# A change to a kernel

A Trainium2 kernel in raw Bass. Each change is traced through the code before it is run; then its result is given, and at the end why.

## The inputs

From the reference program:

~~~python
D_MODEL = 1024
BATCH = 1
SEQ = 256
DEPTH = 1
HG_HEADS = 4
HG_KDIM = 128
HG_VDIM = 128
HG_KWIDTH = HG_HEADS * HG_KDIM
HG_WIDTH = HG_HEADS * HG_VDIM
DA_HEADS = 4
DA_HEAD_DIM = 64
DA_WIDTH = DA_HEADS * 2 * DA_HEAD_DIM
MIX_WIDTH = HG_WIDTH + DA_WIDTH
IN_SIZES = (HG_KWIDTH, HG_KWIDTH, HG_WIDTH, HG_WIDTH, DA_WIDTH, DA_WIDTH, DA_WIDTH)
IN_WIDTH = sum(IN_SIZES)
D_FF = -(-8 * D_MODEL // (3 * 256)) * 256
CHUNK = 64
Q_BLOCK = 128
EPS = 1e-6
N_MOD = 6
GLA_HEADS = 4
GLA_DK = 128
GLA_DV = 256
GLA_QK = GLA_HEADS * GLA_DK
GLA_V = GLA_HEADS * GLA_DV
GLA_GATE_RANK = 16
GLA_GATE_TEMP = 16.0
RET_HEADS = 4
RET_DK = 256
RET_DV = 512
RET_QK = RET_HEADS * RET_DK
RET_V = RET_HEADS * RET_DV
ROPE_BASE = 10000.0
IN_SPLITS = (GLA_QK, GLA_QK, GLA_V, GLA_V, GLA_GATE_RANK, RET_QK, RET_QK, RET_V, RET_V, D_MODEL, D_MODEL)
D_IN = sum(IN_SPLITS)
N_GROUPS = 4
EXPERTS_PER_GROUP = 8
N_EXPERTS = N_GROUPS * EXPERTS_PER_GROUP
TOP_K_IN_GROUP = 2
EXPERT_HIDDEN = 512
def setup_inputs(seed=0):
    out = dict(first_inputs(seed))
    for name, value in second_inputs(seed + 1).items():
        if name != "x":
            out[name + "_2"] = value
    return out
def setup_inputs(seed=0):
    import zlib
    import numpy as np
    out = dict(_drawn_inputs(seed))
    spreads = {}
    factors = {'hgrn_gnorm_w': 3.169,
     'diff_lambda_k1': 5.668,
     'diff_lambda_q2': 5.68,
     'diff_subln_w': 7.13,
     'norm2_w': 5.772,
     'gla_norm_w_2': 11.398,
     'ret_norm_w_2': 11.847,
     'router_group_b_2': 9.086,
     'norm_ffn_w_2': 3.438,
     'router_expert_b_2': 8.0}
    for name, (base, spread) in spreads.items():
        noise = np.random.default_rng([zlib.crc32(name.encode()), seed]).standard_normal(out[name].shape)
        drawn = base * np.exp(spread * noise) if base else spread * noise
        out[name] = __import__('jax').numpy.asarray(drawn.astype(out[name].dtype))
    for name, factor in factors.items():
        out[name] = (out[name] * factor).astype(out[name].dtype)
    return out
~~~

## The kernel

This version passes the check below. Parts that the changes do not touch are left out, as marked.

~~~python
import numpy as np
from contextlib import ExitStack
import concourse.bass as bass
from concourse import mybir
from concourse.alu_op_type import AluOpType as ALU
F32 = mybir.dt.float32
F32R = mybir.dt.float32r
I32 = mybir.dt.int32
U32 = mybir.dt.uint32
ACT = mybir.ActivationFunctionType
AXX = mybir.AxisListType.X
P = 128
T = 256
TT = T // P
D = 1024
KC = D // P
EPS = 1e-6
HEADS = 4
# ... lines 19 to 29 left out
ARENA = 23824
LAMBDA_INIT = 0.2
# ... lines 32 to 38 stand in the diff
    def wait_ge(self, sem, value):
        if value > self.met.get(sem.num, 0):
            self.eng.wait_ge(sem, value)
            self.met[sem.num] = value
class Gemm:
    def __init__(self, name, src, xbase, kc=KC, cols=512, tok=False, parts=1, part=0, xo=0, step=1, evac="a"):
        self.name, self.src, self.xbase, self.kc, self.cols, self.tok = name, src, xbase, kc, cols, tok
        self.parts, self.part, self.xo, self.step, self.evac = parts, part, xo, step, evac
        self.per = UNIT // cols
        self.nu = kc // self.per
        self.nb = TT if tok else (cols + 255) // 256
        rows = SLOT // cols * P
        self.pieces = [src[r:min(r + rows, kc * P), :].rearrange("(k p) n -> p k n", p=P)
                       for r in range(0, kc * P, rows)]
        self.unit0 = self.load0 = 0
        self.banks, self.freed = [], []
# ... lines 55 to 70 left out
def run(steps):
    for _ in steps:
        pass
def build(nc, a, out):
    ctx = ExitStack()
    with ctx:
        def sem(name):
            return ctx.enter_context(nc.semaphore(name))
        def sb(name, shape, dt=F32, ctx=ctx):
            return ctx.enter_context(nc.sbuf_tensor(name, shape, dt))
        arena = sb("arena", [P, ARENA])
        class Region:
            def __init__(self, start=0):
                self.at = start
            def take(self, shape, dt=F32):
                n = int(np.prod(shape[1:]))
                v = arena[0:shape[0], self.at:self.at + n]
                self.at += n
                assert self.at <= ARENA, self.at
                if dt != F32:
                    v = v.bitcast(dt)
                if len(shape) == 3:
                    v = v.rearrange("p (a b) -> p a b", a=shape[1])
                elif len(shape) == 4:
                    v = v.rearrange("p (a b c) -> p a b c", a=shape[1], b=shape[2])
                return v
        base_slots = sb("weights", [P, RING, SLOT])
        ident = sb("ident", [P, P])
        ones = sb("ones", [P, P])
        pcol = sb("pcol", [P, P])
        hT = sb("hT", [P, KC, T])
        modc = sb("modc", [P, 48])
        scl = sb("scl", [P, 16])
        lamrow = sb("lamrow", [1, 4, 64])
        lams = sb("lams", [1, 8])
# ... lines 106 to 110 left out
        small = sb("small", [P, 64])
        c32 = sb("c32", [P, KC, 32])
        fold = sb("fold", [P, 1])
        rstd = sb("rstd", [P, T])
        r1 = sb("r1", [P, T])
        epsc = sb("epsc", [P, 1])
        eps2 = sb("eps2", [P, 1])
        split_memory = ctx.enter_context(ExitStack())
        XH = sb("XH", [P, KC, T], F32R, ctx=split_memory)
        XL = sb("XL", [P, KC, T], F32R, ctx=split_memory)
        WHL = sb("WHL", [P, UNITS, 2, UNIT], F32R, ctx=split_memory)
        bank = [ctx.enter_context(nc.psum_tensor(f"bank{i}", [P, 512], F32)) for i in range(8)]
# ... lines 123 to 131 stand in the diff
        hf = b1.take([P, HEADS, T])
        hg = hf
        aq, ak = (b1.take([P, HEADS, T]) for _ in range(2))
        av = b1.take([P, TT, 512])
        mixT = b1.take([P, KC, T])
        distc = b1.take([P, 384])
        class Gated:
            def __init__(self, sems, base, where, q, k, v, b, dv, escale, oT):
# ... lines 140 to 165 left out
        HG = Gated(gated_sems, gated_base[0], hst, hq, hk, hv, hb, P, 1.0, mixT)
# ... lines 167 to 211 left out
        ss = b5.take([P, 8])
# ... lines 213 to 244 left out
        neglam, subs = small[:, 28:29], small[:, 29:30]
        l0 = pcol[:, ROWS["lb0"]:ROWS["lb0"] + 4]
        l1 = pcol[:, ROWS["lb1"]:ROWS["lb1"] + 4]
        fin8 = pcol[:, ROWS["fin1"]:ROWS["fin1"] + 8]
        mix8 = pcol[:, ROWS["mixn"]:ROWS["mixn"] + 8]
# ... lines 250 to 256 stand in the diff
        for i, c0 in enumerate(range(0, FF, 512)):
            n = min(512, FF - c0)
            G += [Gemm(f"fg{i}", a["w_ffn_gate"][0][:, c0:c0 + n], 16, cols=n),
                  Gemm(f"fu{i}", a["w_ffn_up"][0][:, c0:c0 + n], 16, cols=n, evac="v")]
        for part, (k0, kn) in enumerate([(0, 8), (8, 8), (16, 6)]):
# ... lines 262 to 276 left out
        by = {g.name: g for g in G}
        class Signals:
            pass
        S = Signals()
        S.res = sem("residual")
        S_ev = {"a": sem("evacuated_by_act"), "v": sem("evacuated_by_dve")}
        units, nbank, nev = [], 0, {"a": 0, "v": 0, "r": 0}
        for g in G:
# ... lines 285 to 291 left out
            if g.part == g.parts - 1:
                for i in range(g.nb):
                    if g.evac == "r":
                        g.freed.append((S.res, nev["r"] + 2))
                        nev["r"] += 2
# ... lines 297 to 303 stand in the diff
        s_slot = [sem(f"slot{i}_loaded") for i in range(RING)]
        for name in order:
            for i in range(len(by[name].pieces) if name in by else 2):
                slot_of[name, i] = (nload % RING, 16 * (nload // RING + 1))
                nload += 1
        def in_slot(name, i, kc, cols):
            return base_slots[:, slot_of[name, i][0], 0:kc * cols].rearrange("p (k n) -> p k n", k=kc)
        def landed(name, i):
            s, n = slot_of[name, i]
            return s_slot[s], n
        def unit_weights(g, u):
            kc = g.pieces[u // 2].shape[1]
# ... lines 316 to 332 left out
        S.w_hi, S.w_lo, S.mm = sem("weights_hi"), sem("weights_lo"), sem("unit_multiplied")
        S.x_hi, S.x_lo = sem("x_hi"), sem("x_lo")
        S.d_ident, S.d_x, S.d_rows, S.d_lam = sem("d_ident"), sem("d_x"), sem("d_rows"), sem("d_lam")
# ... lines 336 to 347 stand in the diff
         S.da_d) = diff_sems
        S.hg_n, S.hg_g = sem("hg_normed"), sem("hg_gated")
        S.wm = sem("norm_weights")
        S.r1, S.rs2 = sem("first_norm_sum"), sem("second_norm_sum")
        S.u2, S.fin_a, S.fin_v, S.fin = (sem("first_norm_" + n) for n in ("u", "rms", "rstd", "out"))
        S.zz, S.z, S.dec_a, S.dec_v, S.gb = (sem("gla_" + n) for n in (
            "gate_pe", "gate", "decay_act", "decay_dve", "decay_sum"))
        S.oGn = sem("gla_normed")
        S.rot_v, S.rot_a, S.rot_o = (sem("rotary_" + n) for n in ("dve", "act", "pool"))
# ... lines 357 to 364 left out
        S.g_done = sem("gate_done")
        S.merged, S.xt2, S.xt2c = sem("merged"), sem("h_turned"), sem("h_tokens")
        S.ssq = sem("token_squares")
        S.rn_v, S.rn_a, S.uT, S.uTc, S.lg, S.lgc, S.lgt, S.rt, S.rp, S.posc, S.ex_a, S.ex_b = (
            sem("route_" + n) for n in ("norm_dve", "norm_act", "u_turned", "u_features", "logits", "logits_copy",
                                        "logits_turned", "dve", "places", "place_copy", "exp_group", "exp_second"))
        S.m_slots, S.m_ch, S.m_xa, S.m_xv, S.m_gu, S.m_h1, S.m_h2, S.m_wt, S.m_wc, S.m_cb, S.m_ht, S.m_hc, S.m_dn, S.m_yv, S.m_ya = (
            sem("moe_" + n) for n in ("slots", "chosen", "x_act", "x_dve", "gate_up", "gate", "hidden", "weights_turned",
                                      "weights_copy", "combined", "hidden_turned", "hidden_copy", "down", "y_dve", "y_act"))
        S.ov_v, S.ov_p = sem("over_dve"), sem("over_pe")
        S.acc = sem("moe_added")
        def tensor(e):
            w = Waits(e)
            free = {}
            def clear(b):
                if b in free:
                    w.wait_ge(*free[b])
            def spin(b, n):
                clear(b)
                for _ in range(n):
                    e.matmul(bank[b][:, 0:P], ident[:, :], ident[:, :], start=True, stop=True)
            def norm_sums(i):
                clear(4)
                for k in range(KC):
                    w.wait_ge(S.consts, 1)
                    w.wait_ge(S.sq, KC * i + k + 1)
                    ins = e.matmul(bank[4][:, 0:T], ones[:, :], scratch[:, k, :], start=k == 0, stop=k == KC - 1,
# ... lines 392 to 416 stand in the diff
                    yield
            def gemm(name, before=None):
                g = by[name]
# ... lines 420 to 450 left out
            def gated(L, ready, values_ready):
                yield
                n = 0
                for li, m in enumerate(LEVELS):
# ... lines 455 to 458 left out
                    else:
                        w.wait_ge(*L.at(L.kmul, li))
                        w.wait_ge(*L.at(L.qmul, li))
                        _, Q, K = L.lev[li % 2]
# ... lines 463 to 498 left out
            def diff():
                for step in range(HEADS + 3):
# ... lines 501 to 530 left out
                    for h in {HEADS: (0, 1), HEADS + 1: (2,), HEADS + 2: (3,)}.get(step, ()):
                        clear(6)
                        w.wait_ge(S.da_q, h + 1)
                        e.matmul(bank[6][:, 0:T], ones[:, :], aq[:, h, :], start=True, stop=True).then_inc(S.da_ss, 1)
                        free[6] = (S.da_r, h + 1)
                    yield
            def third_sums(ks):
                for k in ks:
# ... lines 539 to 545 stand in the diff
                    ins.then_inc(S.ss, 1)
                    free[4], free[5] = (S.r1, 1), (S.rs2, 1)
# ... lines 548 to 601 left out
            def combine(p):
                w.wait_ge(S.m_wc, p + 1)
                for n in range(2):
                    w.wait_ge(S.m_ya if n else S.m_yv, p + 1)
                    for j in range(TT):
                        b = 2 * j + n
                        if p == 0:
# ... lines 609 to 644 stand in the diff
            for part in range(3):
                run(gemm(f"dn{part}_0"))
                run(gemm(f"dn{part}_1", (lambda: third_sums(range(4))) if part == 2 else None))
# ... lines 648 to 762 left out
        def scalar(e):
            w = Waits(e)
            split = [0]
            def split_to(n):
                for U in range(split[0], min(n, len(units))):
                    g, u = units[U]
                    w.wait_ge(*landed(g.name, u // 2))
                    if U >= UNITS:
                        w.wait_ge(S.mm, U - UNITS + 1)
                    e.activation(unit_halves(U)[0], unit_weights(g, u), ACT.Copy).then_inc(S.w_hi, 1)
                    split[0] = U + 1
            def gemm(name, evac=None, before=None):
                g = by[name]
                split_to(g.unit0 + 2)
                for u in range(g.nu):
                    U = g.unit0 + u
                    split_to(U + 3 if u == g.nu - 1 else min(U + 3, g.unit0 + g.nu))
                    if u == g.nu // 2 - 1:
                        yield
                if before is not None:
                    before()
                if evac is not None:
                    evac(g)
                yield
            def to_features(dst, base=0, func=ACT.Copy, scale=1.0, after=()):
                def evac(g):
                    for s in after:
                        w.wait_ge(*s)
                    for i, b in enumerate(g.banks):
                        n = min(2, g.cols // P - 2 * i)
                        w.wait_ge(S.mm, g.unit0 + g.nu)
                        e.activation(dst[:, base + 2 * i:base + 2 * i + n, :],
                                     bank[b][:, 0:n * T].rearrange("p (c t) -> p c t", c=n), func,
                                     scale=scale).then_inc(S_ev["a"], 1)
                return evac
# ... lines 798 to 812 left out
            def split_x(idx, k, src, after, shift=None):
                w.wait_ge(*after)
                if x_last(idx):
                    w.wait_ge(S.mm, x_last(idx))
                if shift is None:
                    e.activation(XH[:, k, :], src, ACT.Copy).then_inc(S.x_hi, 1)
                else:
                    e.activation(XH[:, k, :], src, ACT.Identity, bias=shift).then_inc(S.x_hi, 1)
# ... lines 821 to 823 left out
            def norm_rms(i, after):
                w.wait_ge(S.consts, 2)
                e.activation(small[:, 40:41], epsc[:, 0:1], ACT.Sqrt).then_inc(S.sqrt_table, 1)
                for k in range(KC):
                    squares(i, k, after(k))
                w.wait_ge(S.ss, i + 1)
                e.activation(rstd[:, :], bank[4][:, 0:T], ACT.Sqrt, bias=epsc[:, 0:1],
# ... lines 831 to 840 stand in the diff
                    yield
            def gated(L):
                def decay(li):
                    E = L.lev[li % 2][0]
                    w.wait_ge(*L.at(L.sub, L.subs_done(li)))
                    e.activation(E, E, ACT.Exp, scale=L.escale).then_inc(L.exp, 1)
# ... lines 847 to 923 left out
            def retention(lane):
                r = R[lane]
                b0, b1_ = 4 + 2 * lane, 5 + 2 * lane
                for i, h in enumerate(range(lane, HEADS, 2)):
# ... lines 928 to 943 left out
                    e.activation(mean[lane], bank[b0][:, 0:T], ACT.Sqrt, bias=epsc[:, 0:1],
                                 scale=1.0 / 512).then_inc(r.rms, 1)
# ... lines 946 to 953 left out
            def evac_res(c):
                def evac(g):
                    for j, b in enumerate(g.banks):
                        w.wait_ge(*g.freed[j])
                        e.activation(utok[:, j, c * 512:(c + 1) * 512], xtok2[:, j, c * 512:(c + 1) * 512], ACT.Square,
                                     accum_out=ss[:, 2 * j + c:2 * j + c + 1]).then_inc(S.ssq, 1)
                return evac
            def chosen(g):
                for q in (0, 2):
                    w.wait_ge(S.m_ch, 4 * g + q + 1)
# ... lines 964 to 996 stand in the diff
                  (0, ada(range(4, 10))), (-1, gated(HG)), (4, diff()))
# ... lines 998 to 1005 stand in the diff
                    yield from gemm(f"fu{i}", before=(lambda: split_hid(0, 8)) if i == 5 else None)
            weave([gate_up()], (4, ada(range(10, 12))))
            for part, (k0, kn) in enumerate([(0, 8), (8, 8), (16, 6)]):
                if part:
                    split_hid(k0, kn)
# ... lines 1011 to 1017 stand in the diff
            e.activation(rstd[:, :], rstd[:, :], ACT.Sqrt, bias=eps2[:, 0:1], scale=1.0 / D).then_inc(S.rms, 1)
            for k in range(KC):
                split_x(46 + k, k, scratch[:, k, :], (S.u2, k + 1))
            def evac_gd(g):
                w.wait_ge(S.mm, g.unit0 + g.nu)
                e.activation(gd, bank[g.banks[0]][0:16, 0:T], ACT.Copy).then_inc(S_ev["a"], 1)
            run(gemm("gd", evac_gd))
            run(gemm("gq", to_features(gq, scale=float(P) ** -0.5)))
            for h in range(HEADS):
# ... lines 1027 to 1029 left out
                e.activation(z[:, h, :], bank[6 + h // 2][:, h % 2 * T:(h % 2 + 1) * T], ACT.Identity,
                             bias=col("gkb", h)).then_inc(S.z, 1)
# ... lines 1032 to 1104 left out
        def vector(e):
            w = Waits(e)
            split = [0]
            def split_to(n):
                for U in range(split[0], min(n, len(units))):
                    g, u = units[U]
                    hi, lo = unit_halves(U)
                    w.wait_ge(S.w_hi, U + 1)
                    e.tensor_tensor(lo, unit_weights(g, u), hi, ALU.subtract).then_inc(S.w_lo, 1)
                    split[0] = U + 1
            def gemm(name, evac=None, before=None):
                g = by[name]
                split_to(g.unit0 + 2)
                for u in range(g.nu):
                    U = g.unit0 + u
                    split_to(U + 3 if u == g.nu - 1 else min(U + 3, g.unit0 + g.nu))
                    if u == g.nu // 2 - 1:
                        yield
                if before is not None:
                    before()
                if evac is not None:
                    evac(g)
                yield
            def split_x(idx, k, src, shift=None):
                w.wait_ge(S.x_hi, idx + 1)
                if shift is None:
                    e.tensor_tensor(XL[:, k, :], src, XH[:, k, :], ALU.subtract).then_inc(S.x_lo, 1)
                else:
                    e.scalar_tensor_tensor(out=XL[:, k, :], in0=src, scalar=shift, in1=XH[:, k, :], op0=ALU.add,
                                           op1=ALU.subtract).then_inc(S.x_lo, 1)
            def norm_rstd(i):
                w.wait_ge(S.rms, i + 1)
# ... lines 1137 to 1143 stand in the diff
                                               scalar=scl[:, weight + k:weight + k + 1], in1=rstd[:, :],
# ... lines 1145 to 1153 stand in the diff
                    modulation(n)
                    yield
            def gated(L, ready):
                n = [0]
                def decayed(li):
# ... lines 1159 to 1165 left out
                    b, half = L.b, m // 2
# ... lines 1167 to 1222 left out
                e.tensor_scalar(subs, col("subln"), 1.0 - LAMBDA_INIT, None, ALU.mult).then_inc(S.subs, 1)
# ... lines 1224 to 1455 left out
            e.memset(ones[:, :], 1.0).then_inc(S.consts, 1)
            e.memset(epsc[:, :], EPS).then_inc(S.consts, 1)
            e.memset(eps2[:, :], EPS * EPS).then_inc(S.consts, 1)
            e.memset(fold[:, :], 0.0).then_inc(S.consts, 1)
            w.wait_ge(S.consts, 4)
# ... lines 1461 to 1517 stand in the diff
                                ALU.add).then_inc(S.gate_v, 1)
            w.wait_ge(S.gate_v, 4)
            e.tensor_scalar(hf, hf, 1e-18, None, ALU.max).then_inc(S.gate_v, 1)
            w.wait_ge(S.gate_v, 5)
            e.tensor_scalar(hk, hf, -1.0, 1.0, ALU.mult, ALU.add).then_inc(S.gate_v, 1)
            w.wait_ge(S.gate_a, 1)
# ... lines 1524 to 1532 stand in the diff
                                   op1=ALU.mult).then_inc(S.scl, 1)
# ... lines 1534 to 1541 stand in the diff
                    yield from gemm(f"fu{i}", times_gate(4 * i), before=(lambda: split_hid(0, 8)) if i == 5 else None)
            weave([gate_up()], (5, ada(range(10, 12))))
            e.tensor_tensor(wmix[:, 0, :], fin8, mix8, ALU.mult).then_inc(S.wm, 1)
            e.tensor_tensor(wmix[:, 1, :], fin8, fin8, ALU.mult).then_inc(S.wm, 1)
            for part, (k0, kn) in enumerate([(0, 8), (8, 8), (16, 6)]):
                if part:
                    split_hid(k0, kn)
                for c in range(2):
                    run(gemm(f"dn{part}_{c}", residual(40, 4 * c) if part == 2 else None,
                             before=(lambda: weighed_squares(range(4))) if part == 2 and c else None))
            weighed_squares(range(4, KC))
# ... lines 1553 to 1560 stand in the diff
                                           in1=rstd[:, :], op0=ALU.mult, op1=ALU.mult).then_inc(S.u2, 1)
                if k >= 2:
                    split_x(46 + k - 2, k - 2, scratch[:, k - 2, :])
# ... lines 1564 to 1569 left out
                e.scalar_tensor_tensor(out=oG[:, c::2, :], in0=oG[:, c::2, :], scalar=col("glan", c), in1=GL.rs,
                                       op0=ALU.mult, op1=ALU.mult).then_inc(S.oGn, 1)
# ... lines 1572 to 1746 left out
        def gpsimd(e):
            w = Waits(e)
            def gated(L, after):
# ... lines 1750 to 1756 left out
                def keys(li):
                    m = LEVELS[li]
                    E, _, K = L.lev[li % 2]
# ... lines 1760 to 1773 left out
            def rotate():
# ... lines 1775 to 1778 left out
                w.wait_ge(*by["rk1"].freed[1])
                for i, x in enumerate((rq, rk)):
# ... lines 1781 to 1783 left out
                    yield
# ... lines 1785 to 1790 stand in the diff
            e.dma_start(masks, a["masks"].bitcast(U32)[:, 0:len(LEVELS) - 1, :]).then_inc(S.d_masks, 16)
            e.dma_start(distc, a["dist"]).then_inc(S.d_masks, 16)
            run(gated(HG, []))
# ... lines 1794 to 1816 left out
            e.dma_start(iota, a["iota"]).then_inc(S.d_late, 16)
# ... lines 1818 to 1826 stand in the diff
                    for i, src in enumerate(g.pieces):
# ... lines 1828 to 1830 left out
                        e.dma_start(in_slot(name, i, src.shape[1], g.cols), src).then_inc(s_slot[s], 16)
                        free[s] = (S.w_lo, g.unit0 + min(2 * i + 2, g.nu))
                else:
                    n = int(name[3:])
                    for i in range(2):
                        s = slot_of[name, i][0]
                        if s in free:
# ... lines 1838 to 1844 stand in the diff
                    for half in range(2):
                        for s_ in range(2):
                            x = moe_load(p, wi, half, s_)
                            src = a[f"expert_w_{name}_2"][0, 2 * p + s_].rearrange("(p k) n -> p k n", p=P)
# ... lines 1849 to 1872 left out
        def moe_released(x):
# ... lines 1874 to 1876 left out
            half, s_ = divmod(rest - 8, 2)
            return S.m_dn, 8 * p + 4 * half + 2 + s_ + 1
        def picked(g):
            return 16 * g if g else 8
# ... lines 1881 to 1887 stand in the diff
                                 ("fin1", a["final_norm_w"].rearrange("(o n) -> o n", o=1), 8),
# ... lines 1889 to 1897 stand in the diff
            block.sync(sync)
# ... lines 1899 to 1908 left out
        with nc.If(n_over > 0):
            with nc.Fori(0, NE) as ex:
                ws = []
                for i, (name, kc, cols) in enumerate((("gate", KC, HID), ("up", KC, HID), ("down", 4, D))):
# ... lines 1913 to 1915 left out
                    src = a[f"expert_w_{name}_2"][0, bass.ds(ex, 1)].rearrange(rows, p=P)
# ... lines 1917 to 1975 left out
    rest, parts = 2 * np.pi, []
    for bits in (9, 11):
        scale = 2.0 ** (bits - 3)
        part = np.floor(rest * scale * 2.0 ** (0 if not parts else 9)) / (scale * 2.0 ** (0 if not parts else 9))
# ... lines 1980 to 1997 left out
        r1 = t - s
# ... lines 1999 to 2017 left out
~~~

## The check

Each version is built for the chip and then run in the instruction-level simulator with its race detector on. The run must end, and the outputs must be finite and agree with the reference within bounds. A version can fail by a data race, a semaphore race, a deadlock, NaN or inf, wrong values, a read of memory that it has not written, or a refusal by the build. The simulator fills memory that was never written with NaN and refuses most reads of bytes that still belong to an earlier tile.

## Change 1, to the kernel above

~~~diff
--- before.py
+++ after.py
@@ -32,7 +32,8 @@
 SPAN = [(0, P), (P, 384)]
 MAGIC = 12582912.0
 ROWS = dict(b_ada=0, norm1=48, norm2=56, mixn=64, ffnn=72, fin1=80, lb0=88, lb1=92, gn=96,
-            subln=97, gkb=98, glan=102, retn=104, c=120)
+            subln=97, gkb=98, glan=102, retn=104)
+NROWS = 120
 class Waits:
     def __init__(self, eng):
         self.eng, self.met = eng, {}
@@ -123,9 +124,11 @@
         early = Region()
         prow = early.take([P, P])
         xtok = early.take([P, TT, D])
+        crow = early.take([KC, P])
+        xsq = early.take([P, D])
         scratch = Region(ARENA - 1024 - KC * T).take([P, KC, T])
         mrow = [Region(ARENA - 1024 + 512 * i).take([P, 512]) for i in range(2)]
-        xmod = Region(P).take([P, KC, T])
+        diag = r1[:, :].rearrange("p (j t) -> p j t", j=TT)
         b1 = Region()
         hq, hk, hb = (b1.take([P, HEADS, T]) for _ in range(3))
         hv = b1.take([P, TT, 512])
@@ -250,7 +253,9 @@
         w2 = a["w_in_2"][0]
         win = lambda i: a["w_in"][0][:, i * 512:(i + 1) * 512]
         GG, RQ, RK, RV, RG, MA, MB = 2048, 3088, 4112, 5136, 7184, 9232, 10256
-        G = [Gemm("hf", win(1), 0), Gemm("hq", win(0), 0), Gemm("aq", win(4), 0), Gemm("ak", win(5), 0),
+        half = lambda name, i, part: Gemm(f"{name}{part}", win(i)[part * 512:(part + 1) * 512, :], 0, kc=4, parts=2, part=part,
+                                          xo=4 * part)
+        G = [half("hf", 1, 0), half("hq", 0, 0), half("hf", 1, 1), half("hq", 0, 1), Gemm("aq", win(4), 0), Gemm("ak", win(5), 0),
              Gemm("av", win(6), 0, tok=True), Gemm("hv", win(2), 0, tok=True), Gemm("hg", win(3), 0),
              Gemm("wo0", a["w_out"][0][0:512, :], 8, kc=4, cols=D, parts=2, part=0),
              Gemm("wo1", a["w_out"][0][512:D, :], 8, kc=4, cols=D, parts=2, part=1, xo=4, evac="r")]
@@ -297,7 +302,8 @@
                     else:
                         nev[g.evac] += 1
                         g.freed.append((S_ev[g.evac], nev[g.evac]))
-        order = (["ada0", "ada1", "ada2", "ada3", "hf", "hq", "aq", "ada4", "ada5", "ak", "ada6", "ada7", "av",
+        ADA = [0, 2, 1] + list(range(3, 12))
+        order = (["ada0", "ada2", "hf0", "hq0", "ada1", "ada3", "hf1", "hq1", "aq", "ada4", "ada5", "ak", "ada6", "ada7", "av",
                   "ada8", "ada9", "hv", "hg", "wo0", "wo1", "fg0", "fu0", "fg1", "ada10", "ada11"]
                  + [g.name for g in G[by["fu1"].unit0 and G.index(by["fu1"]):]])
         slot_of, nload = {}, 0
@@ -336,12 +342,14 @@
         S.d_masks, S.d_gup, S.d_rotary, S.d_late = sem("d_masks"), sem("d_gup"), sem("d_rotary"), sem("d_late")
         LATE = 11 * 16
         S.consts, S.rows_T, S.pcol, S.cT = sem("consts"), sem("rows_T"), sem("pcol"), sem("cT")
-        S.xT, S.hT_a, S.hT_v = sem("xT"), sem("hT_by_act"), sem("hT_by_dve")
-        S.ada_p, S.ada_a, S.mod, S.xn = (sem(n) for n in ("ada_pe", "ada_act", "ada_mod", "x_normed"))
+        S.xT, S.hT_v = sem("xT"), sem("hT")
+        S.ada_s, S.ada_a, S.ada_t, S.mod = (sem(n) for n in ("ada_sums", "ada_rows", "ada_turned", "ada_mod"))
+        S.x_a, S.x_v, S.x_p = (sem("start_by_" + n) for n in ("act", "dve", "pe"))
+        X_SQUARES, X_RMS, X_RSTD, X_BOUNDS, X_LAMBDA = 2, 3, 4, 5, 6
         S.sqrt_table, S.sq, S.sqw, S.ss, S.rms, S.rstd, S.nrm = (sem("norm_" + n) for n in (
             "table", "squares", "weighed_squares", "sums", "rms", "rstd", "scaled"))
-        S.scl, S.lb_v, S.lb_a, S.lam_v, S.lam_a, S.lam_p, S.chain = (sem(n) for n in (
-            "scl", "bounds_dve", "bounds_act", "lambda_dve", "lambda_act", "lambda_pe", "chain"))
+        S.scl, S.lb_v, S.lam_v, S.lam_p, S.chain = (sem(n) for n in (
+            "scl", "bounds_dve", "lambda_dve", "lambda_pe", "chain"))
         S.gate_v, S.gate_a, S.hb = sem("forget_dve"), sem("forget_act"), sem("forget_sum")
         S.subs = sem("subln_scaled")
         (S.da_s, S.da_b, S.da_m, S.da_e, S.da_n, S.da_w, S.da_t, S.da_c, S.da_v, S.da_o, S.da_q, S.da_ss, S.da_r,
@@ -392,25 +400,25 @@
                                    skip_group_check=True)
                 ins.then_inc(S.ss, 1)
                 free[4] = (S.rms, i + 1)
-            def ada_sum(n):
-                b = 6 + n % 2
+            def ada_sum(i):
+                b = 6 + i % 2
                 clear(b)
                 w.wait_ge(S.cT, 1)
                 for r in range(2):
-                    w.wait_ge(*landed(f"ada{n}", r))
+                    w.wait_ge(*landed(f"ada{ADA[i]}", r))
                     for q in range(4):
                         ins = e.matmul(bank[b][32 * q:32 * q + 32, :], c32[:, 4 * r + q, :],
-                                       in_slot(f"ada{n}", r, 4, 512)[:, q, :], start=r == 0, stop=r == 1)
-                ins.then_inc(S.ada_p, 1)
-            def ada_turn(n):
-                b = 6 + n % 2
+                                       in_slot(f"ada{ADA[i]}", r, 4, 512)[:, q, :], start=r == 0, stop=r == 1)
+                ins.then_inc(S.ada_s, 1)
+            def ada_turn(i):
+                b = 6 + i % 2
                 w.wait_ge(S.consts, 5)
-                w.wait_ge(S.ada_a, n + 1)
+                w.wait_ge(S.ada_a, i + 1)
                 for c in range(4):
-                    ins = e.matmul(bank[b][:, c:c + 1], mrow[n % 2][:, c * P:(c + 1) * P], fold[:, :], start=True,
+                    ins = e.matmul(bank[b][:, c:c + 1], mrow[i % 2][:, c * P:(c + 1) * P], fold[:, :], start=True,
                                    stop=True)
-                ins.then_inc(S.ada_p, 1)
-                free[b] = (S.mod, n + 1)
+                ins.then_inc(S.ada_t, 1)
+                free[b] = (S.mod, i + 1)
             def ada(step, ns):
                 for n in ns:
                     step(n)
@@ -539,7 +547,7 @@
                     for i, x in enumerate((scratch, sq2)):
                         if k == 0:
                             clear(4 + i)
-                        w.wait_ge(S.sqw if i else S.sq, k + 1 if i else 2 * KC + k + 1)
+                        w.wait_ge(S.sqw if i else S.sq, k + 1 if i else KC + k + 1)
                         ins = e.matmul(bank[4 + i][:, 0:T], ones[:, :], x[:, k, :], start=k == 0, stop=k == KC - 1,
                                        skip_group_check=True)
                 if k == KC - 1:
@@ -609,36 +617,52 @@
                             clear(b)
                         e.matmul(bank[b][:, :], wpT[p % 2][:, j * P:(j + 1) * P], yo[p % 2][:, n * 512:(n + 1) * 512],
                                  start=p == 0, stop=p == NPAIR - 1, skip_group_check=True).then_inc(S.m_cb, 1)
-            w.wait_ge(S.d_ident, 16)
-            w.wait_ge(S.d_x, 16)
-            for k in range(KC):
-                b = 4 + k % 4
-                clear(b)
-                for j in range(TT):
-                    ins = e.transpose(bank[b][:, j * P:(j + 1) * P], xtok[:, j, k * P:(k + 1) * P], ident[:, :])
-                ins.then_inc(S.xT, 1)
-                free[b] = (S.hT_v if k % 2 else S.hT_a, k // 2 + 1)
-            w.wait_ge(S.d_rows, 14 * 16)
-            e.transpose(bank[0][:, 0:P], prow, ident[:, :]).then_inc(S.rows_T, 1)
+            w.wait_ge(S.d_ident, 32)
+            e.transpose(bank[2][:, 0:KC], crow, ident[0:KC, 0:KC]).then_inc(S.rows_T, 1)
+            free[2] = (S.cT, 1)
+            for j in range(TT):
+                w.wait_ge(S.d_x, 16 * (j + 1))
+                for half in range(2):
+                    b = 4 + 2 * j + half
+                    for k in range(4):
+                        ins = e.transpose(bank[b][:, k * P:(k + 1) * P], xtok[:, j, (4 * half + k) * P:(4 * half + k + 1) * P],
+                                          ident[:, :])
+                    ins.then_inc(S.xT, 1)
+                    free[b] = (S.hT_v, 2 * j + half + 1)
+            w.wait_ge(S.d_rows, 3 * 16)
+            w.wait_ge(S.d_lam, 14 * 16)
+            e.transpose(bank[0][:, 0:NROWS], prow[0:NROWS, :], ident[0:NROWS, 0:NROWS]).then_inc(S.rows_T, 1)
             free[0] = (S.pcol, 1)
-            norm_sums(0)
-            for n in range(4):
-                ada_sum(n)
-                if n == 1:
-                    clear(5)
-                    w.wait_ge(S.lam_v, 4)
-                    e.matmul(bank[5][:, 0:1], ones[0:1, :], lams[0:1, 5:6], start=True, stop=True).then_inc(S.lam_p, 1)
-                    free[5] = (S.lam_v, 5)
-                ada_turn(n)
-            spin(3, 8)
-            run(gemm("hf"))
-            run(gemm("hq"))
+            w.wait_ge(S.consts, 1)
+            for j in range(TT):
+                w.wait_ge(S.x_v, 2 + j)
+                ins = e.matmul(bank[1][:, j * P:(j + 1) * P], ones[:, :], diag[:, j, :], start=True, stop=True)
+            ins.then_inc(S.x_p, 1)
+            free[1] = (S.x_a, X_RSTD)
+            for i in range(2):
+                ada_sum(i)
+                ada_turn(i)
+            w.wait_ge(S.lam_v, 4)
+            e.matmul(bank[3][:, 0:1], ones[0:1, :], lams[0:1, 5:6], start=True, stop=True).then_inc(S.lam_p, 1)
+            free[3] = (S.lam_v, 5)
+            spin(0, 4)
+            run(gemm("hf0"))
+            hq0 = gemm("hq0")
+            next(hq0)
+            ada_sum(2)
+            run(hq0)
+            ada_turn(2)
+            ada_sum(3)
+            ada_turn(3)
+            spin(4, 10)
+            run(gemm("hf1"))
+            run(gemm("hq1"))
             weave([gemm(n) for n in ("aq", "ak", "av", "hv", "hg", "wo0")],
                   (0, ada(ada_sum, range(4, 10))),
-                  (-1, gated(HG, [(S.hb, 1), by["hq"].freed[1]], by["hv"].freed[1])),
+                  (-1, gated(HG, [(S.hb, 1), by["hq1"].freed[1]], by["hv"].freed[1])),
                   (0, ada(ada_turn, range(4, 10))), (4, diff()))
             run(gemm("wo1"))
-            norm_sums(1)
+            norm_sums(0)
             spin(5, 14)
             weave([gemm(f"f{x}{i}") for i in range(6) for x in "gu"], (5, ada(ada_turn, range(10, 12))),
                   (4, ada(ada_sum, range(10, 12))))
@@ -831,10 +855,10 @@
                              scale=1.0 / D).then_inc(S.rms, 1)
             def norm_split(i, base, shift):
                 for k in range(KC):
-                    split_x(base + k, k, scratch[:, k, :], (S.nrm, KC * (i - 1) + k + 1), modc[:, shift + k:shift + k + 1])
-            def ada_row(n):
-                w.wait_ge(S.ada_p, 2 * n + 1)
-                e.activation(mrow[n % 2], bank[6 + n % 2][:, :], ACT.Copy).then_inc(S.ada_a, 1)
+                    split_x(base + k, k, scratch[:, k, :], (S.nrm, KC * (i + 1) + k + 1), modc[:, shift + k:shift + k + 1])
+            def ada_row(i):
+                w.wait_ge(S.ada_s, i + 1)
+                e.activation(mrow[i % 2], bank[6 + i % 2][:, :], ACT.Copy).then_inc(S.ada_a, 1)
             def ada(ns):
                 for n in ns:
                     ada_row(n)
@@ -964,33 +988,39 @@
                     e.activation(xg[:, 2 * q:2 * q + 2, :], bank[4][:, :].rearrange("p (k s) -> p k s", k=2),
                                  ACT.Copy).then_inc(S.m_xa, 1)
             e.dma_start(ident[:, :], a["ident"]).then_inc(S.d_ident, 16)
-            for dst_, src in row_loads(True):
+            for dst_, src in row_loads("act"):
                 e.dma_start(dst_, src).then_inc(S.d_rows, 16)
-            for k in range(0, KC, 2):
-                w.wait_ge(S.xT, k + 1)
-                e.activation(hT[:, k, :], bank[4 + k % 4][:, 0:T], ACT.Copy).then_inc(S.hT_a, 1)
-            w.wait_ge(S.pcol, 1)
-            e.activation(c32[:, :, :], pcol[:, ROWS["c"]:ROWS["c"] + 8].unsqueeze(2).broadcast_to([P, KC, 32]),
-                         ACT.Silu).then_inc(S.cT, 1)
-            norm_rms(0, lambda k: (S.hT_v if k % 2 else S.hT_a, k // 2 + 1))
+            w.wait_ge(S.rows_T, 1)
+            e.activation(c32[:, :, :], bank[2][:, 0:KC].unsqueeze(2).broadcast_to([P, KC, 32]), ACT.Silu).then_inc(S.cT, 1)
+            w.wait_ge(S.consts, 2)
+            e.activation(small[:, 40:41], epsc[:, 0:1], ACT.Sqrt).then_inc(S.sqrt_table, 1)
+            for j in range(TT):
+                w.wait_ge(S.d_x, 16 * (j + 1))
+                e.activation(xsq, xtok[:, j, :], ACT.Square, accum_out=small[:, 44 + j:45 + j]).then_inc(S.x_a, 1)
+            w.wait_ge(S.x_a, X_SQUARES)
+            e.activation(small[:, 44:46], small[:, 44:46], ACT.Sqrt, bias=epsc[:, 0:1], scale=1.0 / D).then_inc(S.x_a, 1)
+            w.wait_ge(S.x_p, 1)
+            e.activation(rstd[:, :], bank[1][:, 0:T], ACT.Copy).then_inc(S.x_a, 1)
             ada_row(0)
             w.wait_ge(S.lb_v, 3)
-            e.activation(small[:, 20:28], small[:, 20:28], ACT.Exp).then_inc(S.lb_a, 1)
+            e.activation(small[:, 20:28], small[:, 20:28], ACT.Exp).then_inc(S.x_a, 1)
             w.wait_ge(S.lam_v, 2)
-            e.activation(lams[:, 2:4], lams[:, 0:2], ACT.Exp).then_inc(S.lam_a, 1)
-            for n in range(1, 4):
-                ada_row(n)
-            w.wait_ge(S.scl, 1)
-            w.wait_ge(S.xn, 2)
-            for k in range(KC):
-                e.activation(XH[:, k, :], scratch[:, k, :], ACT.Identity, bias=modc[:, k:k + 1],
-                             scale=scl[:, k:k + 1]).then_inc(S.x_hi, 1)
-                if k == 0:
-                    split_to(2)
-            run(gemm("hf", to_features(hf, func=ACT.Sigmoid)))
+            e.activation(lams[:, 2:4], lams[:, 0:2], ACT.Exp).then_inc(S.x_a, 1)
+            ada_row(1)
+            def first_split(half):
+                for k in range(4 * half, 4 * half + 4):
+                    split_x(k, k, scratch[:, k, :], (S.nrm, k + 1), modc[:, k:k + 1])
+                    if k == 0:
+                        split_to(2)
+            first_split(0)
+            split_to(4)
+            ada_row(2)
+            ada_row(3)
+            first_split(1)
+            run(gemm("hf1", to_features(hf, func=ACT.Sigmoid)))
             w.wait_ge(S.gate_v, 6)
             e.activation(hf, hf, ACT.Ln).then_inc(S.gate_a, 1)
-            run(gemm("hq", to_features(hq)))
+            run(gemm("hq1", to_features(hq)))
             weave([gemm("aq", to_features(aq, scale=0.125)), gemm("ak", to_features(ak)), gemm("av", to_tokens(av)),
                    gemm("hv", to_tokens(hv)), gemm("hg", to_features(hg, func=ACT.Silu, after=[(S.hb, 1)])),
                    out_of_hgrn()],
@@ -998,8 +1028,8 @@
             for k in range(4, KC):
                 split_x(8 + k, k, mixT[:, k, :], (S.da_d, 2 * (k - 3)))
             run(gemm("wo1"))
-            norm_rms(1, lambda k: (S.res, k + 1))
-            norm_split(1, 16, 24)
+            norm_rms(0, lambda k: (S.res, k + 1))
+            norm_split(0, 16, 24)
             def gate_up():
                 for i in range(6):
                     yield from gemm(f"fg{i}", to_features(hid, 4 * i, func=ACT.Silu))
@@ -1011,7 +1041,7 @@
                 run(gemm(f"dn{part}_0"))
                 run(gemm(f"dn{part}_1", before=third_first if part == 2 else None))
             third_squares(range(4, KC))
-            w.wait_ge(S.ss, 3)
+            w.wait_ge(S.ss, 2)
             e.activation(r1[:, :], bank[4][:, 0:T], ACT.Copy).then_inc(S.r1, 1)
             w.wait_ge(S.rs2, 1)
             w.wait_ge(S.consts, 3)
@@ -1137,7 +1167,7 @@
                 e.reciprocal(rstd[:, :], rstd[:, :]).then_inc(S.rstd, 1)
             def norm_apply(i, base, weight, shift):
                 w.wait_ge(S.rstd, i + 1)
-                w.wait_ge(S.scl, i + 1)
+                w.wait_ge(S.scl, i + 3)
                 for k in range(KC + 2):
                     if k < KC:
                         e.scalar_tensor_tensor(out=scratch[:, k, :], in0=hT[:, k, :],
@@ -1145,9 +1175,10 @@
                                                op0=ALU.mult, op1=ALU.mult).then_inc(S.nrm, 1)
                     if k >= 2:
                         split_x(base + k - 2, k - 2, scratch[:, k - 2, :], modc[:, shift + k - 2:shift + k - 1])
-            def modulation(n):
-                w.wait_ge(S.ada_p, 2 * n + 2)
-                e.tensor_tensor(modc[:, 4 * n:4 * n + 4], bank[6 + n % 2][:, 0:4], pcol[:, 4 * n:4 * n + 4],
+            def modulation(i):
+                n = ADA[i]
+                w.wait_ge(S.ada_t, i + 1)
+                e.tensor_tensor(modc[:, 4 * n:4 * n + 4], bank[6 + i % 2][:, 0:4], pcol[:, 4 * n:4 * n + 4],
                                 ALU.add).then_inc(S.mod, 1)
             def ada(ns):
                 for n in ns:
@@ -1461,57 +1492,69 @@
             for q in range(4):
                 ins = e.memset(fold[32 * q:32 * q + 1, :], 1.0)
             ins.then_inc(S.consts, 1)
-            w.wait_ge(S.d_lam, 64)
-            e.tensor_tensor(lamrow[:, 0::2, :], lamrow[:, 0::2, :], lamrow[:, 1::2, :], ALU.mult).then_inc(S.lam_v, 1)
-            w.wait_ge(S.lam_v, 1)
-            e.tensor_reduce(lams[:, 0:2], lamrow[:, 0::2, :], AXX, ALU.add).then_inc(S.lam_v, 1)
-            for k in range(1, KC, 2):
-                w.wait_ge(S.xT, k + 1)
-                e.tensor_copy(hT[:, k, :], bank[4 + k % 4][:, 0:T]).then_inc(S.hT_v, 1)
-            w.wait_ge(S.rows_T, 1)
-            e.tensor_copy(pcol[:, :], bank[0][:, 0:P]).then_inc(S.pcol, 1)
+            for j in range(TT):
+                for half in range(2):
+                    i = 2 * j + half
+                    w.wait_ge(S.xT, i + 1)
+                    e.tensor_copy(hT[:, 4 * half:4 * half + 4, j * P:(j + 1) * P],
+                                  bank[4 + i][:, :].rearrange("p (k t) -> p k t", k=4)).then_inc(S.hT_v, 1)
+            w.wait_ge(S.d_ident, 32)
+            w.wait_ge(S.x_a, X_RMS)
+            e.reciprocal(small[:, 44:46], small[:, 44:46]).then_inc(S.x_v, 1)
+            w.wait_ge(S.x_v, 1)
+            for j in range(TT):
+                e.tensor_scalar(diag[:, j, :], ident[:, :], small[:, 44 + j:45 + j], None, ALU.mult).then_inc(S.x_v, 1)
+            w.wait_ge(S.rows_T, 2)
+            e.tensor_copy(pcol[:, 0:NROWS], bank[0][:, 0:NROWS]).then_inc(S.pcol, 1)
             w.wait_ge(S.pcol, 1)
             e.tensor_tensor(mx, l0, l1, ALU.max).then_inc(S.lb_v, 1)
             w.wait_ge(S.lb_v, 1)
             e.tensor_tensor(e0, l0, mx, ALU.subtract).then_inc(S.lb_v, 1)
             e.tensor_tensor(e1, l1, mx, ALU.subtract).then_inc(S.lb_v, 1)
-            norm_rstd(0)
-            w.wait_ge(S.rstd, 1)
-            for half in range(2):
-                ks = slice(4 * half, 4 * half + 4)
-                e.tensor_tensor(scratch[:, ks, :], hT[:, ks, :], rstd[:, :].unsqueeze(1).broadcast_to([P, 4, T]),
-                                ALU.mult).then_inc(S.xn, 1)
+            w.wait_ge(S.d_lam, 14 * 16)
+            e.tensor_tensor(lamrow[:, 0::2, :], lamrow[:, 0::2, :], lamrow[:, 1::2, :], ALU.mult).then_inc(S.lam_v, 1)
+            w.wait_ge(S.lam_v, 1)
+            e.tensor_reduce(lams[:, 0:2], lamrow[:, 0::2, :], AXX, ALU.add).then_inc(S.lam_v, 1)
             modulation(0)
-            w.wait_ge(S.lb_a, 1)
+            w.wait_ge(S.x_a, X_BOUNDS)
             e.tensor_tensor(mx, e0, e1, ALU.add).then_inc(S.lb_v, 1)
             w.wait_ge(S.lb_v, 4)
             e.reciprocal(mx, mx).then_inc(S.lb_v, 1)
             w.wait_ge(S.lb_v, 5)
             e.tensor_tensor(lbc, e0, mx, ALU.mult).then_inc(S.lb_v, 1)
             e.tensor_tensor(oml, e1, mx, ALU.mult).then_inc(S.lb_v, 1)
-            w.wait_ge(S.lam_a, 1)
+            w.wait_ge(S.x_a, X_LAMBDA)
             e.tensor_tensor(lams[:, 4:5], lams[:, 3:4], lams[:, 2:3], ALU.subtract).then_inc(S.lam_v, 1)
             w.wait_ge(S.lam_v, 3)
             e.tensor_scalar(lams[:, 5:6], lams[:, 4:5], -LAMBDA_INIT, None, ALU.add).then_inc(S.lam_v, 1)
+            modulation(1)
+            def first_norm(half):
+                ks = slice(8 + 4 * half, 12 + 4 * half)
+                w.wait_ge(S.mod, 2 * half + 2)
+                e.scalar_tensor_tensor(out=scl[:, 4 * half:4 * half + 4], in0=modc[:, ks], scalar=1.0,
+                                       in1=pcol[:, ROWS["norm1"] + 4 * half:ROWS["norm1"] + 4 * half + 4], op0=ALU.add,
+                                       op1=ALU.mult).then_inc(S.scl, 1)
+                w.wait_ge(S.scl, half + 1)
+                w.wait_ge(S.x_a, X_RSTD)
+                for k in range(4 * half, 4 * half + 5):
+                    if k < 4 * half + 4:
+                        w.wait_ge(S.hT_v, 2 * TT)
+                        e.scalar_tensor_tensor(out=scratch[:, k, :], in0=hT[:, k, :], scalar=scl[:, k:k + 1],
+                                               in1=rstd[:, :], op0=ALU.mult, op1=ALU.mult).then_inc(S.nrm, 1)
+                    if k > 4 * half:
+                        split_x(k - 1, k - 1, scratch[:, k - 1, :], modc[:, k - 1:k])
+                        if k == 1:
+                            split_to(1)
+            first_norm(0)
+            split_to(3)
             w.wait_ge(S.lam_p, 1)
-            e.tensor_copy(neglam, bank[5][:, 0:1]).then_inc(S.lam_v, 1)
-            for n in range(1, 4):
-                modulation(n)
-            w.wait_ge(S.mod, 4)
-            e.scalar_tensor_tensor(out=scl[:, 0:8], in0=modc[:, 8:16], scalar=1.0,
-                                   in1=pcol[:, ROWS["norm1"]:ROWS["norm1"] + 8], op0=ALU.add,
-                                   op1=ALU.mult).then_inc(S.scl, 1)
-            w.wait_ge(S.scl, 1)
-            w.wait_ge(S.xn, 2)
-            for k in range(KC):
-                e.tensor_scalar(xmod[:, k, :], scratch[:, k, :], scl[:, k:k + 1], modc[:, k:k + 1], ALU.mult,
-                                ALU.add).then_inc(S.xn, 1)
-                w.wait_ge(S.xn, 3 + k)
-                split_x(k, k, xmod[:, k, :])
-                if k == 0:
-                    split_to(2)
-            run(gemm("hf"))
-            w.wait_ge(*by["hf"].freed[1])
+            e.tensor_copy(neglam, bank[3][:, 0:1]).then_inc(S.lam_v, 1)
+            split_to(4)
+            modulation(2)
+            modulation(3)
+            first_norm(1)
+            run(gemm("hf1"))
+            w.wait_ge(*by["hf1"].freed[1])
             w.wait_ge(S.lb_v, 7)
             for h in range(HEADS):
                 e.tensor_scalar(hf[:, h, :], hf[:, h, :], oml[:, h:h + 1], lbc[:, h:h + 1], ALU.mult,
@@ -1524,9 +1567,9 @@
             w.wait_ge(S.chain, 2)
             e.tensor_tensor_scan(hb.rearrange("p h t -> p (h t)"), chainm[:, :], hf.rearrange("p h t -> p (h t)"), 0.0,
                                  ALU.mult, ALU.add).then_inc(S.hb, 1)
-            run(gemm("hq"))
+            run(gemm("hq1"))
             weave([gemm("aq"), gemm("ak"), gemm("av"), gemm("hv"), gemm("hg"), out_of_hgrn()],
-                  (-1, gated(HG, [(S.hb, 1), by["hq"].freed[1]])), (0, ada(range(4, 10))), (4, diff()))
+                  (-1, gated(HG, [(S.hb, 1), by["hq1"].freed[1]])), (0, ada(range(4, 10))), (4, diff()))
             w.wait_ge(S.mod, 10)
             e.scalar_tensor_tensor(out=scl[:, 8:16], in0=modc[:, 32:40], scalar=1.0,
                                    in1=pcol[:, ROWS["norm2"]:ROWS["norm2"] + 8], op0=ALU.add,
@@ -1534,8 +1577,8 @@
             for k in range(4, KC):
                 split_x(8 + k, k, mixT[:, k, :])
             run(gemm("wo1", residual(16, 0)))
-            norm_rstd(1)
-            norm_apply(1, 16, 8, 24)
+            norm_rstd(0)
+            norm_apply(0, 16, 8, 24)
             def gate_up():
                 for i in range(6):
                     yield from gemm(f"fg{i}")
@@ -1553,8 +1596,8 @@
             w.wait_ge(S.r1, 1)
             e.scalar_tensor_tensor(out=rstd[:, :], in0=r1[:, :], scalar=EPS, in1=bank[5][:, 0:T], op0=ALU.mult,
                                    op1=ALU.add).then_inc(S.rs2, 1)
-            norm_rstd(2)
-            w.wait_ge(S.rstd, 3)
+            norm_rstd(1)
+            w.wait_ge(S.rstd, 2)
             for k in range(KC + 2):
                 if k < KC:
                     e.scalar_tensor_tensor(out=scratch[:, k, :], in0=hT[:, k, :], scalar=wmix[:, 0, k:k + 1],
@@ -1785,6 +1828,8 @@
                     yield
             for i, n in enumerate(["q1", "k1", "q2", "k2"]):
                 e.dma_start(lamrow[:, i, :], a["diff_lambda_" + n]).then_inc(S.d_lam, 16)
+            for dst_, src in row_loads("pool"):
+                e.dma_start(dst_, src).then_inc(S.d_lam, 16)
             e.memset(chainm[:, :], 1.0).then_inc(S.chain, 1)
             w.wait_ge(S.chain, 1)
             e.memset(chainm[:, 0:HEADS * T:CH], 0.0).then_inc(S.chain, 1)
@@ -1818,9 +1863,11 @@
         def sync(e):
             w = Waits(e)
             free = {}
-            for to, src in row_loads(False):
+            e.dma_start(crow, a["c"].rearrange("o (r p) -> (o r) p", p=P)).then_inc(S.d_ident, 16)
+            for j in range(TT):
+                e.dma_start(xtok[:, j, :], a["x"][0, j * P:(j + 1) * P, :]).then_inc(S.d_x, 16)
+            for to, src in row_loads("sp"):
                 e.dma_start(to, src).then_inc(S.d_rows, 16)
-            e.dma_start(xtok, a["x"][0].rearrange("(i p) d -> p i d", p=P)).then_inc(S.d_x, 16)
             for name in order:
                 if name in by:
                     g = by[name]
@@ -1838,7 +1885,7 @@
                             w.wait_ge(*free[s])
                         src = a["w_ada"][0][i * 512:(i + 1) * 512, n * 512:(n + 1) * 512]
                         e.dma_start(in_slot(name, i, 4, 512), src.rearrange("(k p) n -> p k n", p=P)).then_inc(s_slot[s], 16)
-                        free[s] = (S.ada_p, 2 * n + 1)
+                        free[s] = (S.ada_s, ADA.index(n) + 1)
             for p in range(NPAIR):
                 for wi, name in enumerate(("gate", "up", "down")):
                     kc = 4 if name == "down" else KC
@@ -1881,7 +1928,7 @@
         def weighed(p):
             return 16 * (p // 2 + 1) + 4 * (p % 2 + 1) - (8 if p + 2 >= NPAIR else 0)
         RT_LG, RT_SEL, RT_DPOS, RT_EG, RT_E2 = 1, 22, 25, 29, 30
-        def row_loads(on_act):
+        def row_loads(queue):
             rows = []
             for name, src, n in [("b_ada", a["b_ada"], 48), ("norm1", a["norm1_w"], 8), ("norm2", a["norm2_w"], 8),
                                  ("mixn", a["norm_mix_w_2"], 8), ("ffnn", a["norm_ffn_w_2"], 8),
@@ -1889,9 +1936,9 @@
                                  ("lb0", a["hgrn_lb_logits"][0:1], 4), ("lb1", a["hgrn_lb_logits"][1:2], 4),
                                  ("gn", a["hgrn_gnorm_w"], 1), ("subln", a["diff_subln_w"], 1),
                                  ("gkb", a["gla_gk_bias_2"], 4), ("glan", a["gla_norm_w_2"], 2),
-                                 ("retn", a["ret_norm_w_2"], 16), ("c", a["c"], 8)]:
+                                 ("retn", a["ret_norm_w_2"], 16)]:
                 r = ROWS[name]
-                if (name not in ("c", "b_ada")) == on_act:
+                if {"b_ada": "sp", "norm1": "act", "norm2": "act"}.get(name, "pool") == queue:
                     rows.append((prow[r:r + n, :], src.rearrange("o (r p) -> (o r) p", p=P)))
             return rows
         with nc.Block() as block:
~~~

### Trace

1. Hunks in order.
- `ROWS` loses `c`; `NROWS = 120`.
- `crow` and `xsq` join region `early`; `xmod` goes; `diag` views `r1`.
- `hf` and `hq` become halves `hf0,hq0,hf1,hq1` (kc=4, xo=0/4).
- `ADA` permutes the ada pieces; load order changes.
- Semaphores: `x_a`, `x_v`, `x_p`, `ada_s`, `ada_t` arrive; `hT_a`, `xn`, `ada_p`, `lb_a`, `lam_a` go.
- PE: new start, banks 0 to 7; norm indices drop by one.
- ACT: token squares, rms, copy of bank 1 to `rstd`, split in halves.
- DVE: hT copies, diag, `first_norm`, split.
- Pool: ten row loads on `d_lam`. SP: `crow` on `d_ident`, two x loads on `d_x`.

2. Rows. SP loads b_ada, ACT norm1 and norm2: 3 loads, matching `S.d_rows, 3 * 16`. Pool has mixn, ffnn, fin1, lb0, lb1, gn, subln, gkb, glan and retn: 10, plus 4 lambda loads, 14, so `14 * 16` is a full total. Rows 0..119 are contiguous (104+16=120), and the transpose reads `prow[0:NROWS, :]` against a 120x120 identity. No row is unwritten. These waits ask for the whole count, so arrival order is irrelevant.

3. Identity and c. ACT adds 16 and SP adds 16 on `d_ident`; PE and DVE both wait for 32. `crow` [8,128] becomes bank 2 [128,8]. ACT waits `rows_T` 1, then builds c32. DVE waits `rows_T` 2 for `prow`, from the same in-order PE.

4. Arena. prow is 0..128, xtok 128..2176, crow 2176..2304, xsq 2304..3328. hq, hk and hb cover 0..3072 and hv 3072..4096. The first writer there is DVE's `hk`, after `by["hf1"].freed[1]`, an ACT evacuation following all squares and PE transposes. scratch starts at 23824-1024-2048=20752 and mrow at 22800. These places are disjoint or ordered.

5. Banks at the start. Transposes go to banks 4,5 (j=0) and 6,7 (j=1); DVE copies bank `4 + i` after `xT >= i+1`. `ada_sum(0)` clears bank 6 on hT_v 3, and `ada_sum(1)` bank 7 on hT_v 4. Bank 1 carries x_a 4, bank 2 cT 1, bank 3 lam_v 5. `spin(0,4)` clears on pcol. The hf/hq bank assignment is in left-out lines; the interleaved dn parts use the same mechanism, but its text is not visible, so it supports nothing either way.

6. Can the start deadlock? ACT x_a counts: squares 1,2; rms 3; rstd copy 4; bounds 5; lambda 6, equal to the constants. DVE x_v 1 is the reciprocal and 2,3 are the diags; PE waits 2 then 3, then x_p 1. ACT takes x_p, copies, then `ada_row(0)` needs ada_s 1. `ada_turn(0)` needs ada_a 1. DVE publishes lb_v 3 and lam_v 2 before `modulation(0)`, so ACT reaches x_a 6. DVE makes lam_v 4 before `modulation(1)`, and PE waits for lam_v 4 after `ada_turn(1)`, whose ada_a 2 follows x_a 6. No cycle appears.

7. First half. `first_norm(0)` waits mod 2: i=0 and i=1 give n=0 and n=2, modc 0:4 and 8:12, exactly what it reads. `first_norm(1)` waits mod 4, adding n=1 (4:8) and n=3 (12:16). nrm goes to 4, then 8; ACT waits k+1. DVE `split_to(1)`, 3, 4 follow ACT's 2, 4. PE runs hf0 (units 0,1), one yield of hq0, then `ada_sum(2)`; ACT's `ada_row(2)` comes after `split_to(4)`, so those units are prepared. A ring split needing mm 1 waits on hf0's first unit, which already has its inputs. The rest of hq0 needs w_lo 4, issued before `modulation(2)`. This closes too.

8. Later counts. scl: 2 from the halves, then 3; `norm_apply(0,...)` waits `i + 3`=3. nrm waits `KC * (i + 1) + k + 1`=9..16. third sums wait `KC + k + 1`, ss 2 and rstd 2. All shift by the one removed norm.

9. Arithmetic. Square with accum over 1024 gives the sum per token; sqrt(sum/D+eps), reciprocal, diagonal, then ones times diagonal broadcasts rstd over partitions. This is the same norm. In-place steps wait: x_a 2 before Sqrt, x_v 1 before diag. The two Square activations both write whole `xsq` with only a d_x wait between them; nothing reads it. Does this write-after-write count as unordered? ACT's queue is strict FIFO per the Trainium skill, which does not say when the second write may land. The fold code waits `S.consts, 4` before rewriting `fold`, so this remains a second possible fault.

10. x loads. SP issues:
`e.dma_start(xtok[:, j, :], ...).then_inc(S.d_x, 16)` for j=0 and j=1, with no wait between. Consumers are PE, `w.wait_ge(S.d_x, 16 * (j + 1))`, then transposes of `xtok[:, 0, :]`; and ACT, the same wait before Square. At j=0 the value is 16. Which increments can supply it? Each load spreads over 16 engines (128 partitions), each posting +1 separately. Suppose 15 shares of load 0 and one share of load 1 have landed: the count is 16, yet eight partitions of `xtok[:, 0, :]` are missing. The Trainium skill's DMA page (why a DMA increments its semaphore by 16) names precisely this: two DMAs in flight on one semaphore let the first threshold pass early. It also says completion on one issuing queue is not FIFO.

11. Does another wait cover j=0? PE earlier waits only d_ident 32 and, by then, c's load; ACT waits rows_T 1 and consts 2. None depends on load 0 of x. `crow` precedes it on SP but proves nothing about it. The wait for 32 at j=1 is a total, but comes after the j=0 reads. Elsewhere each ring slot has its own semaphore, with reload gated by `free[s]`, so those thresholds are not shared this way.

12. Weighing. Counts, banks, ranges and the halved GEMM feed close. The partial wait `d_x >= 16` can be met by increments of either x load, and it is the first such wait reached on PE and ACT. The xsq double write ranks behind it. The remaining doubt is whether the detector treats two loads of one queue as ordered. The forecast is a semaphore race on `d_x`.

Verdict before the run: it fails with a semaphore race (chance of passing: 36 in 100).

### Result

The version failed with a semaphore race.

~~~text
SemaphoreRace: Activation (I-698) waits for semaphore $142 d_x >= 16, which can be met by SP (I-53) (incremented it to 16) and also by SP (I-54) (incremented it to 32): on hardware the wait may pass after either.
~~~

## Trying a fix

Step 10 found this fault. SP's I-53 and I-54 are the two unordered `xtok` loads, both counted on `d_x`, so Activation's I-698, `d_x >= 16` at j=0, can pass on shares of either. PE has the same wait. Both need the full count, 32.

~~~diff
--- before.py
+++ after.py
@@ -622,5 +622,5 @@
             free[2] = (S.cT, 1)
             for j in range(TT):
-                w.wait_ge(S.d_x, 16 * (j + 1))
+                w.wait_ge(S.d_x, 16 * TT)
                 for half in range(2):
                     b = 4 + 2 * j + half
@@ -996,5 +996,5 @@
             e.activation(small[:, 40:41], epsc[:, 0:1], ACT.Sqrt).then_inc(S.sqrt_table, 1)
             for j in range(TT):
-                w.wait_ge(S.d_x, 16 * (j + 1))
+                w.wait_ge(S.d_x, 16 * TT)
                 e.activation(xsq, xtok[:, j, :], ACT.Square, accum_out=small[:, 44 + j:45 + j]).then_inc(S.x_a, 1)
             w.wait_ge(S.x_a, X_SQUARES)
~~~

Two loads add 32 in all, so a wait for 32 leaves no increment of `d_x` uncounted on either engine, and no semaphore is added. SP issues both loads without waiting for a consumer, so no cycle arises. The loads stay split, but the first tile now waits for the second. The main risk is a hidden fault: the two Square writes to `xsq`, or something in left-out lines. Chance of passing: 72 in 100.

The patched version failed with a data race.

~~~text
RaceCondition: Single-core race (core 0)
WRITE(arena) without proper synchronization with prior op WRITE(arena) which is Activation instruction #6, but this WRITE is only synchronized with Activation instructions through #0.
Prior Instruction I-698 : ACT Activation wait:S[d_x]>=32 out=[dt.float32@arena_set+2304:[[23824, 128], [1, 1024]], dt.float32@small_set+44:[[64, 128], [1, 1]]] in=[dt.float32@arena_set+128:[[23824, 128], [1, 1024]], 0, 1, 0] func=ActivationFunctionType.Square  update:S[start_by_act]++1
Current Instruction I-699 : ACT Activation out=[dt.float32@arena_set+2304:[[23824, 128], [1, 1024]], dt.float32@small_set+45:[[64, 128], [1, 1]]] in=[dt.float32@arena_set+1152:[[23824, 128], [1, 1024]], 0, 1, 0] func=ActivationFunctionType.Square  update:S[start_by_act]++1
  F
~~~

### A second try, on top of the first

The first fault is gone: I-698 now waits for `d_x` 32, and the second fault that step 9 suspected shows. Both Squares write all 1024 columns of `xsq`, printed as `arena_set+2304` (128 + 2048 + 128). I-698 reads `xtok` at 128, I-699 at 1152. I-698 adds one to `start_by_act`, which is `S.x_a`, but I-699 carries no wait; queue order alone does not order the two writes. The change brought in `xsq` as one buffer for both turns of the loop. This repair makes the second write follow the completion of the first. `w.wait_ge(S.x_a, j)` asks for 1 at j=1; at j=0 `Waits` drops a wait for 0. This needs neither another buffer nor another semaphore. The next printed activation already waits for `X_SQUARES`.

~~~diff
--- before.py
+++ after.py
@@ -997,4 +997,5 @@
             for j in range(TT):
                 w.wait_ge(S.d_x, 16 * TT)
+                w.wait_ge(S.x_a, j)
                 e.activation(xsq, xtok[:, j, :], ACT.Square, accum_out=small[:, 44 + j:45 + j]).then_inc(S.x_a, 1)
             w.wait_ge(S.x_a, X_SQUARES)
~~~

Only the first Square can raise `x_a` to 1, since every later increment by ACT follows the new wait. The write at j=1 is therefore ordered, no count changes, and the wait cannot block because its producer stands before it. The arena places and later thresholds closed in the trace. What remains is a third fault, hidden so far, in the halved GEMMs or the left-out lines. Chance of passing: 80 in 100.

The patched version passed the check.

The last run confirms that both waits together satisfy the check; the patched version was not run on a chip. Waiting for 32 cures the `d_x` fault but adds more order than needed: work on the first tile gives up its overlap with the second load. Contrary to the first try's "Both need the full count, 32", one semaphore per load in SP's loop would let each consumer wait for 16. The wait on `S.x_a` serialises the Squares.

## Why change 1 failed

The Trainium skill's DMA page decides the first fault: two DMAs in flight on one semaphore can meet the first threshold before the first has landed. It reports stale partitions from this on trn2, so the kernel could give wrong results on a chip; it was not run on one. Before the change there was one load, whose wait for 16 was the full total.

The second fault has its own rule: the check takes two writes of the same SBUF bytes by the Activation engine as ordered only when a wait or an explicit drain shows that the first has completed. It is not a rule for every engine and memory: the matmuls of `spin` write one bank again and again with no wait between them, and the check passes them. Before the change, `xsq` did not exist. Nothing printed reads `xsq`, so there the order of the two writes changes no value that is used. As far as the printed lines show, the wait on `S.x_a` therefore only quiets the check, while the wait for 32 removes a fault that a chip could meet.

The trace in hindsight. Steps 10 and 11 decided the first fault: they listed which increments could supply the wait at j=0 and found no other wait covering that load. Recounted, the 10 + 4 = 14 loads on `d_lam`, 3 on `d_rows`, the arena offsets up to 3328, and the `x_a`, `scl` and `nrm` values agree with the code.

One sentence is false: step 8 ends with "All shift by the one removed norm". That holds for `sq`, `ss` and `rstd`, whose thresholds fall. The `nrm` wait rises from 1..8 to 9..16 because `first_norm` now adds 8 to `nrm`, and the `scl` wait rises from 2 to 3 because the first norm now adds two increments instead of one. The values themselves are right, so the forecast is not affected.

Step 5 left the banks of the halved gemms open, and step 7's unit numbers lean on left-out sizes. The first message settles step 12's doubt for this wait: the increments of `d_x` by the two loads are not taken as ordered, though both loads come from one queue. The second run bears out step 9's suspicion about `xsq`, which the first fault had hidden, and the patched version orders those writes.

To carry over. When a change splits one DMA into several on the same semaphore, check every wait below the new total: unless the later DMA is issued only after that wait is met, or only after the DMAs that the wait counts have completed, its partial increments can satisfy it before the first has landed. Check scratch outputs too: an SBUF buffer that nothing reads still needs a wait or an explicit drain that orders two writes to the same bytes of it if the check is to pass.
